# A change to a kernel

A Trainium2 kernel in Tile. Each change is traced through the code before it is run; then its result is given, and at the end why.

## The inputs

From the reference program:

~~~python
D_MODEL = 1024
BATCH = 1
SEQ = 1024
DEPTH = 1
DEC_BATCH = 8
DEC_SEQ = 16
PAST_LEN = 1024
CHUNK = 64
N_PAST_CHUNKS = 8
BAND = (N_PAST_CHUNKS + 1) * CHUNK
HEAD_DIM = 64
ATT_W = D_MODEL // 2
N_HEADS = ATT_W // HEAD_DIM
CONV_CH = D_MODEL - ATT_W
N_CONV_GROUPS = CONV_CH // HEAD_DIM
MIX_W = ATT_W + CONV_CH
PROJ_W = 3 * ATT_W + 3 * CONV_CH
CONV_W = 3
REL_CLIP = 128
D_FF = ((8 * D_MODEL // 3 + 127) // 128) * 128
EPS = 1e-6
NEG_INF = -1e30
SCALE = HEAD_DIM ** -0.5
kernel_name = "hybrid_streaming_encoder_step"
_first_inputs = setup_inputs
_narrow_inputs = setup_inputs
~~~

The reference program's inputs, by name, type and shape:

~~~text
x_prompt: float32 [1, 1024, 1024]
x_sample: float32 [8, 16, 1024]
cache_attn_k: float32 [1, 8, 512, 8, 64]
cache_attn_v: float32 [1, 8, 512, 8, 64]
state_mix_conv: float32 [1, 8, 2, 512]
state_ffn_conv: float32 [1, 8, 2, 5632]
ln1: float32 [1, 1024]
w_in: float32 [1, 1024, 3072]
rel_table: float32 [1, 8, 257]
conv_w: float32 [1, 3, 512]
attn_g: float32 [1, 512]
conv_g: float32 [1, 512]
w_out: float32 [1, 1024, 1024]
ln2: float32 [1, 1024]
w_up: float32 [1, 1024, 5632]
fconv_w: float32 [1, 3, 5632]
fconv_b: float32 [1, 5632]
w_down: float32 [1, 2816, 1024]
final_norm: float32 [1024]
~~~

## The kernel

This version passes the check below. Parts that the changes do not touch are left out, as marked.

~~~python
from collections import deque
from contextlib import ExitStack
import numpy as np
import concourse.bass as bass
import concourse.tile as tile
from concourse import mybir
from concourse._compat import with_exitstack
F32 = mybir.dt.float32
R32 = mybir.dt.float32r
AF = mybir.ActivationFunctionType
ALU = mybir.AluOpType
P = 128
D = 1024
KT = 8
NB = 3
BT = 384
TOK = 1152
SEQ = 1024
NS = 8
TS = 16
NF = 22
PAIRS = 4
PAST = 512
NK = PAST + TS
EXT = 2 + SEQ + NS * (TS + 2)
CV = EXT - 2
EPS = 1e-6
NEG = -1e30
C_ID, C_ONE, C_IND, C_ST, C_SM, C_SC, C_END = 0, 128, 129, 161, 289, 293, 294
def ext_parts(t, b):
    if b < 2:
        return [((0, BT), t[:, 2 + b * BT : 2 + (b + 1) * BT])]
    smp = t[:, 2 + SEQ :].rearrange("p (s w) -> p s w", w=TS + 2)
    return [((0, 256), t[:, 2 + 768 : 2 + SEQ]), ((256, 384), smp[:, :, 2 : TS + 2])]
def conv_parts(t, b):
    if b < 2:
        return [((0, BT), t[:, b * BT : (b + 1) * BT])]
    smp = t[:, 2 + SEQ : 2 + SEQ + NS * (TS + 2)].rearrange("p (s w) -> p s w", w=TS + 2)
    return [((0, 256), t[:, 768:SEQ]), ((256, 384), smp[:, :, 0:TS])]
def like(ap, ref):
    if len(ref.shape) == 3:
        return ap.rearrange("p (s t) -> p s t", t=TS)
    return ap
@with_exitstack
def body(ctx: ExitStack, tc: tile.TileContext, A: dict):
    nc = tc.nc
    PSUM = bass.MemoryType.PSUM
    act, vec, pool, pe, sync = nc.scalar, nc.vector, nc.gpsimd, nc.tensor, nc.sync
    cp = ctx.enter_context(tc.tile_pool(name="cp", bufs=1))
    wp = ctx.enter_context(tc.tile_pool(name="wp", bufs=2))
    hp = ctx.enter_context(tc.tile_pool(name="hp", bufs=5))
    pa = ctx.enter_context(tc.tile_pool(name="pa", bufs=4, space=PSUM))
    dp = ctx.enter_context(tc.tile_pool(name="dp", bufs=1, space=bass.MemoryType.DRAM))
    x2d = [dp.tile([P, TOK], F32, name=f"x2d{c}", tag=f"x2d{c}") for c in range(KT)]
    cst = cp.tile([P, C_END], F32, name="cst")
    vecs = cp.tile([P, 36], F32, name="vecs")
    cw = cp.tile([P, 4, 3], F32, name="cw")
    chist = cp.tile([P, 4, NS, 2], F32, name="chist")
    cpst = cp.tile([P, 4, 2], F32, name="cpst")
    fw = cp.tile([P, 2 * NF, 4], F32, name="fw")
    RB = cp.tile([P, TOK], F32, name="RB")
    RT = cp.tile([P, 9], F32, name="RT")
    selr = cp.tile([P, P], R32, name="selr")
    ident = cst[:, C_ID : C_ID + P]
    selc = cst[:, C_SC : C_SC + 1]
    allone = cp.tile([P, P], F32, name="allone")
    pool.memset(allone, 1.0)
    ind = cst[:, C_IND : C_IND + 32]
    selt = [cst[:, C_ST + 64 * h : C_ST + 64 * h + 64] for h in range(2)]
    smask = cst[:, C_SM : C_SM + 4]
    ln1, ln2, fing = vecs[:, 0:8], vecs[:, 8:16], vecs[:, 16:24]
    again, cgain = vecs[:, 24:28], vecs[:, 28:32]
    def bank(name):
        return pa.tile([P, 512], F32, tag="a", name=name)
    def load_w(src, wh=None, wl=None):
        wr = wp.tile([P, 1024], F32, tag="wr", name="wr")
        sync.dma_start(wr, src)
        if wh is None:
            wh = wp.tile([P, 1024], R32, tag="wh", name="wh")
            wl = wp.tile([P, 1024], R32, tag="wl", name="wl")
        act.activation(wh, wr, AF.Copy)
        vec.tensor_tensor(wl, wr, wh.bitcast(F32), ALU.subtract)
        return wh, wl
    def mm3(ps, lh, ll, rh, rl, start, stop):
        pe.matmul(ps, lh, rh, start=start, stop=False)
        pe.matmul(ps, lh, rl, start=False, stop=False)
        pe.matmul(ps, ll, rh, start=False, stop=stop)
    def unit(w, H, L, b, ks=range(KT), ps=None):
        wh, wl = w
        ps = bank("pu")[:, :BT] if ps is None else ps
        for k in ks:
            c = slice(k * P, (k + 1) * P)
            bs = slice(b * BT, (b + 1) * BT)
            mm3(ps, wh[:, c], wl[:, c], H(k)[:, bs], L(k)[:, bs], k == 0, k == KT - 1)
        return ps
    def rsqrt(tp, ve, out, npart=P, tag="h", width=BT, bufs=4):
        r = tp.tile([P, width], F32, tag=tag, name="rsr", bufs=bufs)[:npart, : ve.shape[1]]
        t = tp.tile([P, width], F32, tag=tag, name="rst", bufs=bufs)[:npart, : ve.shape[1]]
        act.activation(r, ve, AF.Sqrt)
        vec.reciprocal(r, r)
        vec.tensor_tensor(t, r, r, ALU.mult)
        vec.scalar_tensor_tensor(t, t, -0.5, ve, ALU.mult, ALU.mult)
        vec.scalar_tensor_tensor(out, t, 1.5, r, ALU.add, ALU.mult)
    def rstd_of(tp, rows, weight, rt, bank):
        n = len(rows)
        ps = bank("rs")
        for t, row in enumerate(rows):
            pe.matmul(ps[:, t : t + 1], row, weight, start=True, stop=True)
        ve = tp.tile([P, 9], F32, tag="rv", name="ve", bufs=4)[:, :n]
        vec.tensor_scalar(ve, ps[:, :n], EPS, None, ALU.add)
        rsqrt(tp, ve, rt, tag="rv", width=9, bufs=4)
        for lo in range(0, n, 3):
            ps = bank("rb")
            for t in range(lo, lo + 3):
                d = tp.tile([P, P], F32, tag="s", name="rd", bufs=4)
                vec.tensor_scalar(d, allone, rt[:, t : t + 1], None, ALU.mult)
                pe.matmul(ps[:, (t - lo) * P : (t - lo + 1) * P], d, ident, start=True, stop=True)
            yield lo // 3, ps[:, :BT]
    def block_rstd(tp, part, sq, rt, bank):
        st = bank("st")
        for k in range(KT):
            c = slice(32 * (k % 4), 32 * (k % 4) + 32)
            pe.matmul(st[c, :BT], allone[:, :32], sq(k), start=k < 4, stop=k >= 4)
        act.activation(part, st[:, :BT], AF.Copy)
        rows = [part[:, t * P : (t + 1) * P] for t in range(3)]
        ((_, ps),) = rstd_of(tp, rows, selc, rt, bank)
        return ps
    XH = [hp.tile([P, 4, TOK], R32, tag="H", name=f"XH{i}") for i in range(2)]
    XL = [hp.tile([P, 4, TOK], R32, tag="H", name=f"XL{i}") for i in range(2)]
    def xh(k):
        return XH[k // 4][:, k % 4]
    def xl(k):
        return XL[k // 4][:, k % 4]
    AR = hp.tile([P, 4, TOK], F32, tag="H", name="AR")
    with ExitStack() as s2:
        p2a = s2.enter_context(tc.tile_pool(name="p2a", bufs=1))
        p2 = s2.enter_context(tc.tile_pool(name="p2", bufs=1))
        pst = s2.enter_context(tc.tile_pool(name="pst", bufs=1, space=PSUM))
        def big(dt=F32, name="t"):
            return p2.tile([P, EXT], dt, tag="t", name=name, bufs=3)
        def small(name, dt=F32):
            return p2.tile([P, BT], dt, tag="h", name=name, bufs=4)
        def scrap(name):
            return p2.tile([P, P], F32, tag="s", name=name, bufs=4)
        def half(name):
            return p2.tile([P, 9 * 256], F32, tag="V2", name=name, bufs=2)
        def load_x(b):
            xr = [p2a.tile([P, 2, BT], F32, tag="k4", name="xr", bufs=6) for _ in range(4)]
            for q in range(4):
                sync.dma_start(xr[q], A["x"][b, :, 2 * q : 2 * q + 2])
            return xr
        def split_x(b, xr):
            bs = slice(b * BT, (b + 1) * BT)
            for k in range(KT):
# ... lines 155 to 159 left out
            for q in range(4):
                act.activation(xr[q], xr[q], AF.Square)
        def rstd_x(b, xr):
            ps = block_rstd(p2, small("rp"), lambda k: xr[k // 2][:, k % 2], RT[:, 3 * b : 3 * b + 3], wide)
            vec.tensor_copy(RB[:, b * BT : (b + 1) * BT], ps)
        def wide(name):
            return pst.tile([P, 1024], F32, tag="T" if name == "rs" else "S", name=name)
        def group_norm(src, gain):
            st = bank("pg")
            for b in range(NB):
                sq = small("gsq")
                act.activation(sq, src[:, b * BT : (b + 1) * BT], AF.Square)
                pe.matmul(st[32 * b : 32 * b + 32, :BT], ind, sq, start=True, stop=True)
            ve = small("gve")
            vec.tensor_scalar(ve[:96], st[:96, :BT], EPS, None, ALU.add)
            y = small("gy")
            rsqrt(p2, ve[:96], y[:96], 96)
            yh, yl = small("yh", R32), small("yl", R32)
            act.activation(yh[:96], y[:96], AF.Copy)
            vec.tensor_tensor(yl[:96], y[:96], yh[:96].bitcast(F32), ALU.subtract)
            def rest():
                for b in range(NB):
                    ex = bank("pe")[:, :BT]
                    rs = slice(32 * b, 32 * b + 32)
                    pe.matmul(ex, selr[rs], yh[rs], start=True, stop=False)
                    pe.matmul(ex, selr[rs], yl[rs], start=False, stop=True)
                    v = src[:, b * BT : (b + 1) * BT]
                    vec.scalar_tensor_tensor(v, v, gain, ex, ALU.mult, ALU.mult)
            return rest
        VH = {}
        def v_tile(hf, w, tt):
            ps = bank("pv")[:, :256]
            for k in range(KT):
                wh, wl = w[k // 4]
                ks = slice((k % 4) * 256, (k % 4 + 1) * 256)
                xs = slice(tt * P, (tt + 1) * P)
                pe.matmul(ps, xh(k)[:, xs], wh[:, ks], start=k == 0, stop=False)
                pe.matmul(ps, xl(k)[:, xs], wh[:, ks], start=False, stop=False)
                pe.matmul(ps, xh(k)[:, xs], wl[:, ks], start=False, stop=k == KT - 1)
            act.activation(VH[hf][:, tt * 256 : (tt + 1) * 256], ps, AF.Copy, scale=RT[:, tt : tt + 1])
        def v_done(hf):
            v = VH[hf].rearrange("p (t c) -> p t c", t=9)
            pool.dma_start(A["vout"][:, :, hf * 256 : (hf + 1) * 256], v[:, 4:9])
            pool.tensor_copy(VS[:, hf * 256 : (hf + 1) * 256], v[:, 8])
        def v_half(hf):
            w = [load_w(A["wv"][hf, q]) for q in range(2)]
            VH[hf] = half(f"VH{hf}")
            for tt in range(9):
                v_tile(hf, w, tt)
                if tt == 8:
                    v_done(hf)
                yield
        NQ = p2.tile([P, PAIRS, P], F32, name="NQ")
        NKt = p2.tile([P, PAIRS, P], F32, name="NKt")
        VS = p2.tile([P, 512], F32, name="VS")
        QK = {}
        def q_block(w, QF, b, ps=None):
            ps = unit(w, xh, xl, b) if ps is None else ps
            bs = slice(b * BT, (b + 1) * BT)
            vec.scalar_tensor_tensor(QF[:, bs], ps, 0.125, RB[:, bs], ALU.mult, ALU.mult)
        def k_block(w, KF, b, ps=None):
            ps = unit(w, xh, xl, b) if ps is None else ps
            bs = slice(b * BT, (b + 1) * BT)
            vec.tensor_tensor(KF[:, bs], ps, RB[:, bs], ALU.mult)
        def qk_done(g, QF, KF):
            pool.dma_start(A["kout"][g], KF[:, 512:TOK])
            pool.tensor_copy(NQ[:, g], QF[:, SEQ:TOK])
            pool.tensor_copy(NKt[:, g], KF[:, SEQ:TOK])
            QK[g] = QF, KF
        def project_qk(g):
            wq = load_w(A["win"][g])
            QF = big(name="QF")
            for b in range(NB):
                q_block(wq, QF, b)
                yield
            wk = load_w(A["win"][4 + g])
            KF = big(name="KF")
            for b in range(NB):
                k_block(wk, KF, b)
                if b == NB - 1:
                    qk_done(g, QF, KF)
                yield
        def stacks(QF, KF, hd):
            own = slice(64 * hd, 64 * hd + 64)
            oth = slice(64 - 64 * hd, 128 - 64 * hd)
            QS, KH, KL = (p2a.tile([P, SEQ], R32, tag="k4", name=n, bufs=6) for n in ("QS", "KH", "KL"))
# ... lines 246 to 252 left out
        def load_bias(h):
            bt = p2a.tile([P, 640], F32, tag="P", name="bt", bufs=6)
            sync.dma_start(bt, A["tab"][h])
            pool.memset(bt[0:64, 576:640], NEG)
            pool.memset(bt[64:128, 0:64], NEG)
            return bt
        def softmax(S, bias, n, halves):
            SC = p2a.tile([P, 640], F32, tag="P", name="SC", bufs=6)
            nl = p2.tile([P, 2], F32, tag="nl", name="nl", bufs=4)
# ... lines 262 to 275 left out
        def prompt_front(i, st, bt):
            QS, KH, KL = st
            kt0 = max(0, i - 4)
            n = (i - kt0 + 1) * P
            S = pst.tile([P, 1024], F32, tag="S", name="S")
            q = QS[:, i * P : (i + 1) * P]
            parts = [(0, 0, n)] if n <= 512 else [(0, 0, 320), (512, 320, 320)]
            for dst, off, w in parts:
                ks = slice(kt0 * P + off, kt0 * P + off + w)
                pe.matmul(S[:, dst : dst + w], q, KH[:, ks], start=True, stop=False)
                pe.matmul(S[:, dst : dst + w], q, KL[:, ks], start=False, stop=True)
            SC, l = softmax(S, bt[:, 640 - n : 640], n, n > 512)
            pool.tensor_scalar(SC[:, :n], SC[:, :n], l, 0.0, ALU.mult, ALU.add)
            return SC, kt0, n // P
        def prompt_back(SC, n):
            T = pst.tile([P, 1024], F32, tag="T", name="T")
            for c in range(n):
                pe.transpose(T[:, c * P : (c + 1) * P], SC[:, c * P : (c + 1) * P], ident)
            act.activation(SC[:, : n * P], T[:, : n * P], AF.Copy)
        def prompt_pv(h, i, pt):
            O = bank("po")
# ... lines 297 to 310 left out
        def load_kc(g, j):
            KC = []
            for q in range(2):
                kc = p2a.tile([P, 2, NK], F32, tag="k4", name="KC", bufs=6)
                for s in range(2):
                    sync.dma_start(kc[:, s, :PAST], A["kc"][g, 4 * j + 2 * q + s])
                    t0 = (4 * j + 2 * q + s) * TS
                    pool.tensor_copy(kc[:, s, PAST:], NKt[:, g, t0 : t0 + TS])
                KC.append(kc)
            return KC
        def load_vc(g, j):
            VC = []
            for q in range(2):
                vc = p2a.tile([P, 2, 4, P], F32, tag="k4", name="VC", bufs=6)
                for s in range(2):
                    sync.dma_start(vc[:, s], A["vc"][g, 4 * j + 2 * q + s])
                VC.append(vc)
            return VC
        def load_sb(g):
            SB = p2a.tile([P, 640], F32, tag="P", name="SB", bufs=6)
            for s in range(4):
                for hd in range(2):
                    r0 = 32 * s + 16 * hd
                    sync.dma_start(SB[r0 : r0 + 16, :NK], A["tab"][2 * g + hd, 0:TS, :NK])
            return SB
        def sample_front(g, j, SB, KC):
# ... lines 337 to 340 left out
            for hd in range(2):
                rs = slice(64 * hd, 64 * hd + 64)
                pool.tensor_copy(
                    qb[rs, :, 16 * hd : 16 * hd + 16],
                    NQ[rs, g, j * 64 : j * 64 + 64].rearrange("p (s t) -> p s t", t=TS),
                )
            S = pst.tile([P, 1024], F32, tag="S", name="S")
# ... lines 348 to 360 left out
        def sample_t(SC, np_):
            T = pst.tile([P, 1024], F32, tag="T", name="T")
            for c in range(4):
                pe.transpose(T[:, c * P : (c + 1) * P], SC[:, c * P : (c + 1) * P], ident)
            pe.transpose(T[:, 512:640], np_.rearrange("p s t -> p (s t)"), ident)
            act.activation(SC, T[:, :640], AF.Copy)
        def sample_pv(g, j, PT, l, VC):
            O = bank("pso")
            for c in range(4):
                for s in range(4):
                    pe.matmul(
                        O[32 * s : 32 * s + 32, :P],
                        PT[:, c * P + 32 * s : c * P + 32 * s + 32],
                        VC[s // 2][:, s % 2, c],
                        start=c == 0,
                        stop=False,
                    )
            pe.matmul(O[:, :P], PT[:, 512:640], VS[:, g * P : (g + 1) * P], start=False, stop=True)
            om = scrap("om")
            vec.tensor_scalar(om, O[:, :P], l, None, ALU.mult)
            return om
        def sample_out(g, j, om):
            O2 = bank("pso2")
            for hd in range(2):
                rs = slice(64 * hd, 64 * hd + 64)
                pe.matmul(O2[rs, :64], om[:, rs], selt[hd], start=True, stop=True)
            act.activation(AR[:, g, SEQ + 64 * j : SEQ + 64 * j + 64], O2[:, :64], AF.Copy)
        ZH = {}
        def mixer(j):
            wc = load_w(A["win"][12 + j])
            cf = big(name="cf")
            for b in range(NB):
                ps = unit(wc, xh, xl, b)
                bs = slice(b * BT, (b + 1) * BT)
                vec.tensor_tensor(cf[:, bs], ps, RB[:, bs], ALU.mult)
                yield
            wu = load_w(A["win"][16 + j])
            ext = big(name="ext")
            pool.memset(ext[:, 0:2], 0.0)
            smp = ext[:, 2 + SEQ :].rearrange("p (s w) -> p s w", w=TS + 2)
            pool.tensor_copy(smp[:, :, 0:2], chist[:, j])
            for b in range(NB):
                ps = unit(wu, xh, xl, b)
                bs = slice(b * BT, (b + 1) * BT)
                hu = small("hu")
                vec.tensor_tensor(hu, ps, RB[:, bs], ALU.mult)
                for (lo, hi), dst in ext_parts(ext, b):
                    vec.tensor_tensor(dst, like(hu[:, lo:hi], dst), like(cf[:, b * BT + lo : b * BT + hi], dst), ALU.mult)
                yield
            pool.tensor_copy(cpst[:, j], ext[:, SEQ : SEQ + 2])
            pool.tensor_copy(chist[:, j], smp[:, :, TS : TS + 2])
            cv = big(name="cv")
            act.activation(cv[:, :CV], ext[:, 0:CV], AF.Copy, scale=cw[:, j, 0:1])
            for i in (1, 2):
                vec.scalar_tensor_tensor(cv[:, :CV], ext[:, i : i + CV], cw[:, j, i : i + 1], cv[:, :CV], ALU.mult, ALU.add)
            wb = load_w(A["win"][8 + j])
            if j % 2 == 0:
                ZH[j // 2] = half(f"ZH{j // 2}")
            z = ZH[j // 2][:, (j % 2) * TOK : (j % 2 + 1) * TOK]
            for b in range(NB):
                ps = unit(wb, xh, xl, b)
                bs = slice(b * BT, (b + 1) * BT)
                zb = small("zb")
                vec.tensor_tensor(zb, ps, RB[:, bs], ALU.mult)
                for (lo, hi), c in conv_parts(cv, b):
                    vec.tensor_tensor(like(z[:, b * BT + lo : b * BT + hi], c), like(zb[:, lo:hi], c), c, ALU.mult)
                yield
            defer(1, lambda: defer(3, group_norm(z, cgain[:, j : j + 1])))
        fillers, later = deque(), []
        def defer(n, f):
            later.append([n, f])
        def fill(n):
            while n > 0 and fillers:
                try:
                    next(fillers[0])
                except StopIteration:
                    fillers.popleft()
                    continue
                n -= 1
                for e in later:
                    e[0] -= 1
                for e in [e for e in later if e[0] <= 0]:
                    later.remove(e)
                    e[1]()
        def drain():
            while fillers:
                fill(1)
# ... lines 448 to 450 left out
        xr = load_x(0)
        wk = load_w(A["win"][4])
        split_x(0, xr)
        QF, KF = big(name="QF"), big(name="KF")
        for b in range(NB):
# ... lines 456 to 462 left out
            k_block(wk, KF, b, pk)
            xr = nxt
        qk_done(0, QF, KF)
        sel = scrap("sel")
        pool.dma_start(sel, A["sel"])
        vec.tensor_copy(selr, sel)
        pool.dma_start(cw, A["cw"])
        pool.dma_start(chist, A["chist"])
        pool.dma_start(fw, A["fw"])
        plan = [(v_half(0), 9, 4), (project_qk(1), 6, 14), (v_half(1), 9, 22), (project_qk(2), 6, 30), (project_qk(3), 6, 46)]
        fillers.extend(f for f, _, _ in plan)
        due, at, t0 = [0.0], 0, 0
        for _, n, t in plan:
            due += [at + n * (x + 1) / (t - t0) for x in range(t - t0)]
            at, t0 = at + n, t
        while len(due) <= 54:
            due.append(float(at))
        while len(due) <= 64:
            due.append(due[-1] + 1.0)
        done = 0
        fill(3)
        done = 3
        st, bt = {}, {}
        for h in range(2):
            st[h] = stacks(*QK[0], h)
            bt[h] = load_bias(h)
        flow = [(h, i) for h in range(8) for i in range(8)]
        pair, prev = [], None
        def finish(prev):
            h, i, p = prev
            prompt_back(p[0], p[2])
            pair.append(p)
        for t, (h, i) in enumerate(flow):
            if i == 6 and 1 <= h < 7:
                st[h + 1] = stacks(*QK[(h + 1) // 2], (h + 1) % 2)
                bt[h + 1] = load_bias(h + 1)
            cur = (h, i, prompt_front(i, st[h], bt[h]))
            if prev is not None:
                finish(prev)
            if t == 54:
                fillers.extend([mixer(0), mixer(1), mixer(2), mixer(3)])
            n = max(0, int(due[t + 1]) - done)
            fill(n)
            done += n
            if len(pair) == 2:
                prompt_pv(prev[0], prev[1] - 1, pair)
                pair.clear()
            prev = cur
        finish(prev)
        fill(1)
        prompt_pv(7, 6, pair)
        order = [(g, j) for g in range(PAIRS) for j in range(2)]
        SB = {0: load_sb(0)}
        KC, VC = {order[0]: load_kc(*order[0])}, {order[0]: load_vc(*order[0])}
        for n, (g, j) in enumerate(order):
            if j == 0 and g + 1 < PAIRS:
                SB[g + 1] = load_sb(g + 1)
            if n + 1 < len(order):
                KC[order[n + 1]] = load_kc(*order[n + 1])
            SC, l, np_ = sample_front(g, j, SB[g], KC[g, j])
            fill(1)
            sample_t(SC, np_)
            fill(1 if n % 2 else 0)
            om = sample_pv(g, j, SC, l, VC[g, j])
            if n + 1 < len(order):
                VC[order[n + 1]] = load_vc(*order[n + 1])
            fill(1 if n == 7 else 0)
            sample_out(g, j, om)
            if j == 1:
                defer(1, lambda g=g: defer(2, group_norm(AR[:, g], again[:, g : g + 1])))
        drain()
        MH, ML = ([hp.tile([P, 4, TOK], R32, tag="H", name=n) for _ in range(2)] for n in ("MH", "ML"))
        def run_later():
            now, later[:] = [f for _, f in later], []
            for f in now:
                f()
        def mh(k):
            return MH[k // 4][:, k % 4]
        def ml(k):
            return ML[k // 4][:, k % 4]
        def split_m(k, parts=1):
            src = AR[:, k] if k < 4 else ZH[(k - 4) // 2][:, (k % 2) * TOK : (k % 2 + 1) * TOK]
            for p in range(parts):
                ps = slice(p * TOK // parts, (p + 1) * TOK // parts)
                act.activation(mh(k)[:, ps], src[:, ps], AF.Copy)
                vec.tensor_tensor(ml(k)[:, ps], src[:, ps], mh(k)[:, ps].bitcast(F32), ALU.subtract)
        split_m(0, 3)
        wo = [load_w(A["wout"][c]) for c in range(2)]
        run_later()
        early = {}
        for k in range(1, 7):
            split_m(k)
        for c, b in ((0, 0), (0, 1), (0, 2)):
            early[c, b] = unit(wo[c], mh, ml, b, range(7))
        run_later()
        assert not later
        split_m(7, 3)
        for (c, b), ps in early.items():
            unit(wo[c], mh, ml, b, [7], ps)
        pool.dma_start(A["cpout"], cpst)
        pool.dma_start(A["csout"], chist)
    ctx2 = ctx.enter_context(ExitStack())
    hq = ctx2.enter_context(tc.tile_pool(name="hq", bufs=3, reuse_waits="tile"))
    p3 = ctx2.enter_context(tc.tile_pool(name="p3", bufs=1, reuse_waits="tile"))
    pb = ctx2.enter_context(tc.tile_pool(name="pb", bufs=4, space=PSUM, reuse_waits="tile"))
    flip = [0]
    def bank(name):
        flip[0] ^= 1
        return (pa if flip[0] else pb).tile([P, 512], F32, tag="a", name=name)
    def big3(name, dt=F32):
        return p3.tile([P, EXT], dt, tag="t", name=name, bufs=4)
    H2 = [q.tile([P, 4, TOK], R32, tag="H", name=f"H2{n}") for n, q in enumerate((hq, hq, hq, hp))]
    H2H, H2L = H2[0::2], H2[1::2]
    def h2h(k):
        return H2H[k // 4][:, k % 4]
    def h2l(k):
        return H2L[k // 4][:, k % 4]
    sqa = big3("sqa")
    for c in range(KT):
        w = wo[c] if c < 2 else load_w(A["wout"][c])
        x2 = big3("x2")
        sync.dma_start(x2[:, :TOK].rearrange("p (b t) -> p b t", b=NB), A["x"][:, :, c].rearrange("b p t -> p b t"))
        for b in range(NB):
            ps = early[c, b] if (c, b) in early else unit(w, mh, ml, b)
            bs = slice(b * BT, (b + 1) * BT)
            vec.tensor_tensor(x2[:, bs], ps, x2[:, bs], ALU.add)
        pool.dma_start(x2d[c], x2[:, :TOK])
        for bs in [slice(0, TOK)] if c < KT - 1 else [slice(b * BT, (b + 1) * BT) for b in range(NB)]:
            act.activation(h2h(c)[:, bs], x2[:, bs], AF.Copy, scale=ln2[:, c : c + 1])
# ... lines 592 to 600 left out
    ACC = [hp.tile([P, 4, TOK], F32, tag="H", name=f"ACC{i}") for i in range(2)]
    for c in range(KT):
        sync.dma_start(ACC[c // 4][:, c % 4], x2d[c])
    fhist = p3.tile([P, 2 * NF, NS, 2], F32, tag="fhist", name="fhist")
    fpst = p3.tile([P, 2 * NF, 2], F32, tag="fpst", name="fpst")
    sync.dma_start(fhist, A["fhist"])
    U0, U1 = (hp.tile([P, 4 * TOK], R32, tag="H", name=f"U{i}") for i in range(2))
    AHL = [(u[:, o : o + TOK], u[:, o + TOK : o + 2 * TOK]) for u, o in ((U0, 0), (U0, 2 * TOK), (U1, 0))]
    W1 = p3.tile([P, 2048], R32, name="W1")
    WD = [(u[:, o : o + 1024], u[:, o + 1024 : o + 2048]) for u, o in ((U1, 2 * TOK), (W1, 0))]
    def spread_rstd2():
        rows = [sqa[:, t * P : (t + 1) * P] for t in range(9)]
        for b, ps in rstd_of(p3, rows, cst[:, C_ONE : C_ONE + 1], RT, bank):
            vec.tensor_copy(RB[:, b * BT : (b + 1) * BT], ps)
    def up_tile(n, between=None):
        w = load_w(A["wup"][n])
        ext = big3("fe")
        pool.memset(ext[:, 0:2], 0.0)
        smp = ext[:, 2 + SEQ :].rearrange("p (s w) -> p s w", w=TS + 2)
        pool.tensor_copy(smp[:, :, 0:2], fhist[:, n])
        pss = []
        if between is not None:
            pss = [unit(w, h2h, h2l, b) for b in range(NB)]
            between()
        for b in range(NB):
            ps = pss[b] if pss else unit(w, h2h, h2l, b)
            for (lo, hi), dst in ext_parts(ext, b):
                vec.tensor_tensor(dst, like(ps[:, lo:hi], dst), like(RB[:, b * BT + lo : b * BT + hi], dst), ALU.mult)
        pool.tensor_copy(fpst[:, n], ext[:, SEQ : SEQ + 2])
        pool.tensor_copy(fhist[:, n], smp[:, :, TS : TS + 2])
        cv = big3("fc")
        act.activation(cv[:, :CV], ext[:, 0:CV], AF.Identity, scale=fw[:, n, 0:1], bias=fw[:, n, 3:4])
        for i in (1, 2):
            vec.scalar_tensor_tensor(cv[:, :CV], ext[:, i : i + CV], fw[:, n, i : i + 1], cv[:, :CV], ALU.mult, ALU.add)
        return cv
    def act_tile(f, dst):
        ga = up_tile(f, spread_rstd2 if f == 0 else None)
        act.activation(ga[:, :CV], ga[:, :CV], AF.Silu)
        va = up_tile(NF + f)
        m = va
        vec.tensor_tensor(m[:, :SEQ], ga[:, :SEQ], va[:, :SEQ], ALU.mult)
        gs, vs = (
            t[:, 2 + SEQ : 2 + SEQ + NS * (TS + 2)].rearrange("p (s w) -> p s w", w=TS + 2)[:, :, 0:TS] for t in (ga, va)
        )
        ms = p3.tile([P, P], F32, tag="s", name="ms", bufs=4)
        vec.tensor_tensor(ms.rearrange("p (s t) -> p s t", t=TS), gs, vs, ALU.mult)
        hi, lo = dst if dst is not None else (big3("ah", R32), big3("al", R32))
        for src, o, n in ((m, 0, SEQ), (ms, SEQ, P)):
            act.activation(hi[:, o : o + n], src[:, :n], AF.Copy)
            vec.tensor_tensor(lo[:, o : o + n], src[:, :n], hi[:, o : o + n].bitcast(F32), ALU.subtract)
        return hi, lo
    def down(acts, wd, units):
        for c, b in units:
            ps = bank("pd")[:, :BT]
            bs = slice(b * BT, (b + 1) * BT)
            for n, ((hi, lo), w) in enumerate(zip(acts, wd)):
                cs = slice(c * P, (c + 1) * P)
                mm3(ps, w[0][:, cs], w[1][:, cs], hi[:, bs], lo[:, bs], n == 0, n == len(acts) - 1)
            av = ACC[c // 4][:, c % 4, bs]
            vec.tensor_tensor(av, ps, av, ALU.add)
    every = [(c, b) for c in range(KT) for b in range(NB)]
    prev = None
# ... lines 663 to 670 left out
        prev = [a0, a1], [load_w(A["wdn"][f + n], *(() if last else WD[n])) for n in range(2)]
    def final(b):
        bs = slice(b * BT, (b + 1) * BT)
        sq = hq.tile([P, KT, BT], F32, tag="H", name="sq3")
        for c in range(KT):
            act.activation(sq[:, c], ACC[c // 4][:, c % 4, bs], AF.Square)
        ps = block_rstd(p3, big3("rp")[:, :BT], lambda k: sq[:, k], RT[:, 3 * b : 3 * b + 3], bank)
        for c in range(KT):
            av = ACC[c // 4][:, c % 4, bs]
            vec.scalar_tensor_tensor(av, av, fing[:, c : c + 1], ps, ALU.mult, ALU.mult)
            if c % 2:
                sync.dma_start(A["y"][b, :, c - 1 : c + 1], ACC[c // 4][:, c % 4 - 1 : c % 4 + 1, bs])
    for b in range(NB):
        units = [(c, b) for c in range(KT)]
        down(*prev, units[:3])
        if b:
            final(b - 1)
        down(*prev, units[3:])
    final(NB - 1)
    sync.dma_start(A["fpout"], fpst)
    sync.dma_start(A["fsout"], fhist)
def kernel(**inputs):
    import concourse.bacc as bacc
# ... lines 694 to 698 left out
    def col_tiles(w):
        return w.reshape(KT, P, -1, P).transpose(2, 1, 0, 3).reshape(-1, P, KT * P)
    cst = np.zeros((P, C_END), f32)
    r = np.arange(P)
    cst[:, C_ID : C_ID + P] = np.eye(P)
    cst[:, C_ONE] = 1.0 / D
    cst[::32, C_SC] = 1.0 / D
    cst[:64, C_IND : C_IND + 16] = 1.0 / 64
    cst[64:, C_IND + 16 : C_IND + 32] = 1.0 / 64
    sel = np.zeros((P, P), f32)
    sel[::32, :64] = 1.0
    sel[16::32, 64:] = 1.0
    for h in range(2):
        own = (r[:, None] // 16 % 2) == h
        cst[:, C_ST + 64 * h : C_ST + 64 * h + 64] = own & ((r[:, None] // 32 * 16 + r[:, None] % 16) == np.arange(64))
    cst[:, C_SM : C_SM + 4] = (r[:, None] // 32) == np.arange(4)[None, :]
    def feat(v):
        return v.reshape(-1, P).T
# ... lines 717 to 727 left out
        "win": col_tiles(i["w_in"][0][:, cols]),
# ... lines 729 to 743 left out
    outs = {
        "y": (NB, P, KT, BT),
        "kout": (PAIRS, P, 640),
        "vout": (P, 5, 512),
        "cpout": (P, 4, 2),
        "csout": (P, 4, NS, 2),
# ... lines 750 to 754 left out
    A = {}
    for k, v in ins.items():
        A[k] = nc.dram_tensor("in_" + k, v.shape, mybir.dt.from_np(v.dtype), kind="ExternalInput").ap()
    for k, s in outs.items():
        A[k] = nc.dram_tensor("out_" + k, s, F32, kind="ExternalOutput").ap()
# ... lines 760 to 782 left out
~~~

## The check

Each version is built for the chip and then run in the instruction-level simulator with its race detector on. The run must end, and the outputs must be finite and agree with the reference within bounds. A version can fail by a data race, a semaphore race, a deadlock, NaN or inf, wrong values, a read of memory that it has not written, or a refusal by the build. The simulator fills memory that was never written with NaN and refuses most reads of bytes that still belong to an earlier tile. Tile gives a tile its slot at its first write; tiles of one tag take their slots in the order in which the code first writes them, while other ready work may be reordered; a deadlock over slots is found when the kernel is built.

## Change 1, to the kernel above

~~~diff
--- before.py
+++ after.py
@@ -13,6 +13,7 @@
 D = 1024
 KT = 8
 NB = 3
+GT = 288
 BT = 384
 TOK = 1152
 SEQ = 1024
@@ -26,7 +27,10 @@
 CV = EXT - 2
 EPS = 1e-6
 NEG = -1e30
-C_ID, C_ONE, C_IND, C_ST, C_SM, C_SC, C_END = 0, 128, 129, 161, 289, 293, 294
+C_ID, C_ONE, C_IND, C_SM, C_SC, C_END = 0, 128, 129, 193, 197, 198
+SFILL = (2, 2, 2, 2, 2, 2, 2, 2)
+def PLAN(v, qk, mx):
+    return [(v, 0, 9, 4), (qk, 1, 6, 14), (v, 1, 9, 22), (qk, 2, 6, 30), (mx, 0, 9, 40), (qk, 3, 6, 46), (mx, 1, 9, 62)]
 def ext_parts(t, b):
     if b < 2:
         return [((0, BT), t[:, 2 + b * BT : 2 + (b + 1) * BT])]
@@ -57,16 +61,14 @@
     cw = cp.tile([P, 4, 3], F32, name="cw")
     chist = cp.tile([P, 4, NS, 2], F32, name="chist")
     cpst = cp.tile([P, 4, 2], F32, name="cpst")
-    fw = cp.tile([P, 2 * NF, 4], F32, name="fw")
     RB = cp.tile([P, TOK], F32, name="RB")
     RT = cp.tile([P, 9], F32, name="RT")
-    selr = cp.tile([P, P], R32, name="selr")
+    selr = cp.tile([P, 2, P], R32, name="selr")
     ident = cst[:, C_ID : C_ID + P]
     selc = cst[:, C_SC : C_SC + 1]
-    allone = cp.tile([P, P], F32, name="allone")
+    allone = cp.tile([P, 32], F32, name="allone")
     pool.memset(allone, 1.0)
-    ind = cst[:, C_IND : C_IND + 32]
-    selt = [cst[:, C_ST + 64 * h : C_ST + 64 * h + 64] for h in range(2)]
+    ind = [cst[:, C_IND + 32 * n : C_IND + 32 * n + 32] for n in range(2)]
     smask = cst[:, C_SM : C_SM + 4]
     ln1, ln2, fing = vecs[:, 0:8], vecs[:, 8:16], vecs[:, 16:24]
     again, cgain = vecs[:, 24:28], vecs[:, 28:32]
@@ -93,14 +95,16 @@
             bs = slice(b * BT, (b + 1) * BT)
             mm3(ps, wh[:, c], wl[:, c], H(k)[:, bs], L(k)[:, bs], k == 0, k == KT - 1)
         return ps
-    def rsqrt(tp, ve, out, npart=P, tag="h", width=BT, bufs=4):
+    def rsqrt(tp, ve, out=None, npart=P, tag="h", width=BT, bufs=3):
         r = tp.tile([P, width], F32, tag=tag, name="rsr", bufs=bufs)[:npart, : ve.shape[1]]
         t = tp.tile([P, width], F32, tag=tag, name="rst", bufs=bufs)[:npart, : ve.shape[1]]
         act.activation(r, ve, AF.Sqrt)
         vec.reciprocal(r, r)
         vec.tensor_tensor(t, r, r, ALU.mult)
         vec.scalar_tensor_tensor(t, t, -0.5, ve, ALU.mult, ALU.mult)
+        out = r if out is None else out
         vec.scalar_tensor_tensor(out, t, 1.5, r, ALU.add, ALU.mult)
+        return out
     def rstd_of(tp, rows, weight, rt, bank):
         n = len(rows)
         ps = bank("rs")
@@ -112,15 +116,15 @@
         for lo in range(0, n, 3):
             ps = bank("rb")
             for t in range(lo, lo + 3):
-                d = tp.tile([P, P], F32, tag="s", name="rd", bufs=4)
-                vec.tensor_scalar(d, allone, rt[:, t : t + 1], None, ALU.mult)
+                d = tp.tile([P, P], F32, tag="s", name="rd", bufs=3)
+                vec.tensor_scalar(d, ident, 0.0, rt[:, t : t + 1], ALU.mult, ALU.add)
                 pe.matmul(ps[:, (t - lo) * P : (t - lo + 1) * P], d, ident, start=True, stop=True)
             yield lo // 3, ps[:, :BT]
     def block_rstd(tp, part, sq, rt, bank):
         st = bank("st")
         for k in range(KT):
             c = slice(32 * (k % 4), 32 * (k % 4) + 32)
-            pe.matmul(st[c, :BT], allone[:, :32], sq(k), start=k < 4, stop=k >= 4)
+            pe.matmul(st[c, :BT], allone, sq(k), start=k < 4, stop=k >= 4)
         act.activation(part, st[:, :BT], AF.Copy)
         rows = [part[:, t * P : (t + 1) * P] for t in range(3)]
         ((_, ps),) = rstd_of(tp, rows, selc, rt, bank)
@@ -137,11 +141,11 @@
         p2 = s2.enter_context(tc.tile_pool(name="p2", bufs=1))
         pst = s2.enter_context(tc.tile_pool(name="pst", bufs=1, space=PSUM))
         def big(dt=F32, name="t"):
-            return p2.tile([P, EXT], dt, tag="t", name=name, bufs=3)
+            return p2.tile([P, EXT], dt, tag="t", name=name, bufs=4)
         def small(name, dt=F32):
-            return p2.tile([P, BT], dt, tag="h", name=name, bufs=4)
+            return p2.tile([P, BT], dt, tag="h", name=name, bufs=3)
         def scrap(name):
-            return p2.tile([P, P], F32, tag="s", name=name, bufs=4)
+            return p2.tile([P, P], F32, tag="s", name=name, bufs=3)
         def half(name):
             return p2.tile([P, 9 * 256], F32, tag="V2", name=name, bufs=2)
         def load_x(b):
@@ -164,28 +168,35 @@
             vec.tensor_copy(RB[:, b * BT : (b + 1) * BT], ps)
         def wide(name):
             return pst.tile([P, 1024], F32, tag="T" if name == "rs" else "S", name=name)
-        def group_norm(src, gain):
+        def group_norm(srcs, gains):
             st = bank("pg")
-            for b in range(NB):
-                sq = small("gsq")
-                act.activation(sq, src[:, b * BT : (b + 1) * BT], AF.Square)
-                pe.matmul(st[32 * b : 32 * b + 32, :BT], ind, sq, start=True, stop=True)
-            ve = small("gve")
-            vec.tensor_scalar(ve[:96], st[:96, :BT], EPS, None, ALU.add)
-            y = small("gy")
-            rsqrt(p2, ve[:96], y[:96], 96)
-            yh, yl = small("yh", R32), small("yl", R32)
-            act.activation(yh[:96], y[:96], AF.Copy)
-            vec.tensor_tensor(yl[:96], y[:96], yh[:96].bitcast(F32), ALU.subtract)
+            for n, src in enumerate(srcs):
+                for b in range(4):
+                    sq = small("gsq")[:, :GT]
+                    act.activation(sq, src[:, b * GT : (b + 1) * GT], AF.Square)
+                    pe.matmul(st[32 * b : 32 * b + 32, :GT], ind[n], sq, start=n == 0, stop=n == 1)
+            ve = small("gve")[:, :GT]
+            vec.tensor_scalar(ve, st[:, :GT], EPS, None, ALU.add)
+            y = rsqrt(p2, ve)
+            yh, yl = small("yh", R32)[:, :GT], small("yl", R32)[:, :GT]
+            act.activation(yh, y, AF.Copy)
+            vec.tensor_tensor(yl, y, yh.bitcast(F32), ALU.subtract)
             def rest():
-                for b in range(NB):
-                    ex = bank("pe")[:, :BT]
-                    rs = slice(32 * b, 32 * b + 32)
-                    pe.matmul(ex, selr[rs], yh[rs], start=True, stop=False)
-                    pe.matmul(ex, selr[rs], yl[rs], start=False, stop=True)
-                    v = src[:, b * BT : (b + 1) * BT]
-                    vec.scalar_tensor_tensor(v, v, gain, ex, ALU.mult, ALU.mult)
+                for n, (src, gain) in enumerate(zip(srcs, gains)):
+                    for b in range(4):
+                        ex = bank("pe")[:, :GT]
+                        rs = slice(32 * b, 32 * b + 32)
+                        pe.matmul(ex, selr[rs, n], yh[rs], start=True, stop=False)
+                        pe.matmul(ex, selr[rs, n], yl[rs], start=False, stop=True)
+                        v = src[:, b * GT : (b + 1) * GT]
+                        vec.scalar_tensor_tensor(v, v, gain, ex, ALU.mult, ALU.mult)
             return rest
+        def norm_pair(kind, n):
+            if kind == "a":
+                srcs, gains = [AR[:, 2 * n + m] for m in range(2)], again
+            else:
+                srcs, gains = [ZH[n][:, m * TOK : (m + 1) * TOK] for m in range(2)], cgain
+            defer(1, lambda: defer(3, group_norm(srcs, [gains[:, 2 * n + m : 2 * n + m + 1] for m in range(2)])))
         VH = {}
         def v_tile(hf, w, tt):
             ps = bank("pv")[:, :256]
@@ -209,7 +220,6 @@
                 if tt == 8:
                     v_done(hf)
                 yield
-        NQ = p2.tile([P, PAIRS, P], F32, name="NQ")
         NKt = p2.tile([P, PAIRS, P], F32, name="NKt")
         VS = p2.tile([P, 512], F32, name="VS")
         QK = {}
@@ -223,7 +233,7 @@
             vec.tensor_tensor(KF[:, bs], ps, RB[:, bs], ALU.mult)
         def qk_done(g, QF, KF):
             pool.dma_start(A["kout"][g], KF[:, 512:TOK])
-            pool.tensor_copy(NQ[:, g], QF[:, SEQ:TOK])
+            pool.tensor_copy(AR[:, g, SEQ:TOK], QF[:, SEQ:TOK])
             pool.tensor_copy(NKt[:, g], KF[:, SEQ:TOK])
             QK[g] = QF, KF
         def project_qk(g):
@@ -342,7 +352,7 @@
                 rs = slice(64 * hd, 64 * hd + 64)
                 pool.tensor_copy(
                     qb[rs, :, 16 * hd : 16 * hd + 16],
-                    NQ[rs, g, j * 64 : j * 64 + 64].rearrange("p (s t) -> p s t", t=TS),
+                    AR[rs, g, SEQ + j * 64 : SEQ + j * 64 + 64].rearrange("p (s t) -> p s t", t=TS),
                 )
             S = pst.tile([P, 1024], F32, tag="S", name="S")
             for hf in range(2):
@@ -381,31 +391,31 @@
             return om
         def sample_out(g, j, om):
             O2 = bank("pso2")
+            pick = ident.rearrange("p (s h t) -> p s h t", s=4, h=2)
             for hd in range(2):
                 rs = slice(64 * hd, 64 * hd + 64)
-                pe.matmul(O2[rs, :64], om[:, rs], selt[hd], start=True, stop=True)
+                pe.matmul(O2[rs, :64].rearrange("p (s t) -> p s t", s=4), om[:, rs], pick[:, :, hd], start=True, stop=True)
             act.activation(AR[:, g, SEQ + 64 * j : SEQ + 64 * j + 64], O2[:, :64], AF.Copy)
         ZH = {}
         def mixer(j):
             wc = load_w(A["win"][12 + j])
-            cf = big(name="cf")
-            for b in range(NB):
-                ps = unit(wc, xh, xl, b)
-                bs = slice(b * BT, (b + 1) * BT)
-                vec.tensor_tensor(cf[:, bs], ps, RB[:, bs], ALU.mult)
-                yield
-            wu = load_w(A["win"][16 + j])
             ext = big(name="ext")
             pool.memset(ext[:, 0:2], 0.0)
             smp = ext[:, 2 + SEQ :].rearrange("p (s w) -> p s w", w=TS + 2)
             pool.tensor_copy(smp[:, :, 0:2], chist[:, j])
             for b in range(NB):
+                ps = unit(wc, xh, xl, b)
+                for (lo, hi), dst in ext_parts(ext, b):
+                    rb = RB[:, b * BT + lo : b * BT + hi]
+                    vec.tensor_tensor(dst, like(ps[:, lo:hi], dst), like(rb, dst), ALU.mult)
+                yield
+            wu = load_w(A["win"][16 + j])
+            for b in range(NB):
                 ps = unit(wu, xh, xl, b)
-                bs = slice(b * BT, (b + 1) * BT)
                 hu = small("hu")
-                vec.tensor_tensor(hu, ps, RB[:, bs], ALU.mult)
+                vec.tensor_tensor(hu, ps, RB[:, b * BT : (b + 1) * BT], ALU.mult)
                 for (lo, hi), dst in ext_parts(ext, b):
-                    vec.tensor_tensor(dst, like(hu[:, lo:hi], dst), like(cf[:, b * BT + lo : b * BT + hi], dst), ALU.mult)
+                    vec.tensor_tensor(dst, like(hu[:, lo:hi], dst), dst, ALU.mult)
                 yield
             pool.tensor_copy(cpst[:, j], ext[:, SEQ : SEQ + 2])
             pool.tensor_copy(chist[:, j], smp[:, :, TS : TS + 2])
@@ -425,7 +435,8 @@
                 for (lo, hi), c in conv_parts(cv, b):
                     vec.tensor_tensor(like(z[:, b * BT + lo : b * BT + hi], c), like(zb[:, lo:hi], c), c, ALU.mult)
                 yield
-            defer(1, lambda: defer(3, group_norm(z, cgain[:, j : j + 1])))
+            if j % 2:
+                norm_pair("z", j // 2)
         fillers, later = deque(), []
         def defer(n, f):
             later.append([n, f])
@@ -463,23 +474,18 @@
             k_block(wk, KF, b, pk)
             xr = nxt
         qk_done(0, QF, KF)
-        sel = scrap("sel")
+        sel = small("sel")[:, : 2 * P].rearrange("p (n c) -> p n c", n=2)
         pool.dma_start(sel, A["sel"])
         vec.tensor_copy(selr, sel)
         pool.dma_start(cw, A["cw"])
         pool.dma_start(chist, A["chist"])
-        pool.dma_start(fw, A["fw"])
-        plan = [(v_half(0), 9, 4), (project_qk(1), 6, 14), (v_half(1), 9, 22), (project_qk(2), 6, 30), (project_qk(3), 6, 46)]
+        plan = [(f(n), k, t) for f, n, k, t in PLAN(v_half, project_qk, mixer)]
         fillers.extend(f for f, _, _ in plan)
         due, at, t0 = [0.0], 0, 0
         for _, n, t in plan:
             due += [at + n * (x + 1) / (t - t0) for x in range(t - t0)]
             at, t0 = at + n, t
-        while len(due) <= 54:
-            due.append(float(at))
-        while len(due) <= 64:
-            due.append(due[-1] + 1.0)
-        done = 0
+        due += [float(at)] * 64
         fill(3)
         done = 3
         st, bt = {}, {}
@@ -499,8 +505,6 @@
             cur = (h, i, prompt_front(i, st[h], bt[h]))
             if prev is not None:
                 finish(prev)
-            if t == 54:
-                fillers.extend([mixer(0), mixer(1), mixer(2), mixer(3)])
             n = max(0, int(due[t + 1]) - done)
             fill(n)
             done += n
@@ -509,11 +513,13 @@
                 pair.clear()
             prev = cur
         finish(prev)
+        fillers.extend([mixer(2), mixer(3)])
         fill(1)
         prompt_pv(7, 6, pair)
         order = [(g, j) for g in range(PAIRS) for j in range(2)]
         SB = {0: load_sb(0)}
         KC, VC = {order[0]: load_kc(*order[0])}, {order[0]: load_vc(*order[0])}
+        outs = []
         for n, (g, j) in enumerate(order):
             if j == 0 and g + 1 < PAIRS:
                 SB[g + 1] = load_sb(g + 1)
@@ -522,14 +528,17 @@
             SC, l, np_ = sample_front(g, j, SB[g], KC[g, j])
             fill(1)
             sample_t(SC, np_)
-            fill(1 if n % 2 else 0)
-            om = sample_pv(g, j, SC, l, VC[g, j])
+            if outs:
+                sample_out(*outs.pop())
+                if n in (4, 8):
+                    norm_pair("a", n // 4 - 1)
+            fill(SFILL[n] - 1)
+            outs.append((g, j, sample_pv(g, j, SC, l, VC[g, j])))
             if n + 1 < len(order):
                 VC[order[n + 1]] = load_vc(*order[n + 1])
-            fill(1 if n == 7 else 0)
-            sample_out(g, j, om)
-            if j == 1:
-                defer(1, lambda g=g: defer(2, group_norm(AR[:, g], again[:, g : g + 1])))
+        fill(1)
+        sample_out(*outs.pop())
+        norm_pair("a", 1)
         drain()
         MH, ML = ([hp.tile([P, 4, TOK], R32, tag="H", name=n) for _ in range(2)] for n in ("MH", "ML"))
         def run_later():
@@ -549,18 +558,15 @@
         split_m(0, 3)
         wo = [load_w(A["wout"][c]) for c in range(2)]
         run_later()
-        early = {}
-        for k in range(1, 7):
+        for k in (1, 4, 5):
             split_m(k)
-        for c, b in ((0, 0), (0, 1), (0, 2)):
-            early[c, b] = unit(wo[c], mh, ml, b, range(7))
+        ready = {(0, b): unit(wo[0], mh, ml, b, (0, 1, 4, 5)) for b in range(NB)}
         run_later()
         assert not later
-        split_m(7, 3)
-        for (c, b), ps in early.items():
-            unit(wo[c], mh, ml, b, [7], ps)
-        pool.dma_start(A["cpout"], cpst)
-        pool.dma_start(A["csout"], chist)
+        for k in (2, 3, 6, 7):
+            split_m(k, 3)
+        for (c, b), ps in ready.items():
+            unit(wo[c], mh, ml, b, (2, 3, 6, 7), ps)
     ctx2 = ctx.enter_context(ExitStack())
     hq = ctx2.enter_context(tc.tile_pool(name="hq", bufs=3, reuse_waits="tile"))
     p3 = ctx2.enter_context(tc.tile_pool(name="p3", bufs=1, reuse_waits="tile"))
@@ -583,7 +589,7 @@
         x2 = big3("x2")
         sync.dma_start(x2[:, :TOK].rearrange("p (b t) -> p b t", b=NB), A["x"][:, :, c].rearrange("b p t -> p b t"))
         for b in range(NB):
-            ps = early[c, b] if (c, b) in early else unit(w, mh, ml, b)
+            ps = ready[c, b] if (c, b) in ready else unit(w, mh, ml, b)
             bs = slice(b * BT, (b + 1) * BT)
             vec.tensor_tensor(x2[:, bs], ps, x2[:, bs], ALU.add)
         pool.dma_start(x2d[c], x2[:, :TOK])
@@ -604,6 +610,8 @@
     fhist = p3.tile([P, 2 * NF, NS, 2], F32, tag="fhist", name="fhist")
     fpst = p3.tile([P, 2 * NF, 2], F32, tag="fpst", name="fpst")
     sync.dma_start(fhist, A["fhist"])
+    fw = p3.tile([P, 2 * NF, 4], F32, name="fw")
+    sync.dma_start(fw, A["fw"])
     U0, U1 = (hp.tile([P, 4 * TOK], R32, tag="H", name=f"U{i}") for i in range(2))
     AHL = [(u[:, o : o + TOK], u[:, o + TOK : o + 2 * TOK]) for u, o in ((U0, 0), (U0, 2 * TOK), (U1, 0))]
     W1 = p3.tile([P, 2048], R32, name="W1")
@@ -642,7 +650,7 @@
         gs, vs = (
             t[:, 2 + SEQ : 2 + SEQ + NS * (TS + 2)].rearrange("p (s w) -> p s w", w=TS + 2)[:, :, 0:TS] for t in (ga, va)
         )
-        ms = p3.tile([P, P], F32, tag="s", name="ms", bufs=4)
+        ms = p3.tile([P, P], F32, tag="s", name="ms", bufs=3)
         vec.tensor_tensor(ms.rearrange("p (s t) -> p s t", t=TS), gs, vs, ALU.mult)
         hi, lo = dst if dst is not None else (big3("ah", R32), big3("al", R32))
         for src, o, n in ((m, 0, SEQ), (ms, SEQ, P)):
@@ -703,14 +711,12 @@
     cst[:, C_ID : C_ID + P] = np.eye(P)
     cst[:, C_ONE] = 1.0 / D
     cst[::32, C_SC] = 1.0 / D
-    cst[:64, C_IND : C_IND + 16] = 1.0 / 64
-    cst[64:, C_IND + 16 : C_IND + 32] = 1.0 / 64
-    sel = np.zeros((P, P), f32)
-    sel[::32, :64] = 1.0
-    sel[16::32, 64:] = 1.0
-    for h in range(2):
-        own = (r[:, None] // 16 % 2) == h
-        cst[:, C_ST + 64 * h : C_ST + 64 * h + 64] = own & ((r[:, None] // 32 * 16 + r[:, None] % 16) == np.arange(64))
+    for n in range(4):
+        c = C_IND + 48 * (n // 2) + 8 * (n % 2)
+        cst[64 * (n % 2) : 64 * (n % 2) + 64, c : c + 8] = 1.0 / 64
+    sel = np.zeros((P, 2, P), f32)
+    for n in range(4):
+        sel[8 * n :: 32, n // 2, 64 * (n % 2) : 64 * (n % 2) + 64] = 1.0
     cst[:, C_SM : C_SM + 4] = (r[:, None] // 32) == np.arange(4)[None, :]
     def feat(v):
         return v.reshape(-1, P).T
~~~

### Trace

1. The hunks in order.
   - Constants: GT=288, C_END 294→198, SFILL, PLAN.
   - Pool `cp`: `fw` leaves, `selr` becomes [P,2,P], `allone` [P,32], `ind` a list of two, `selt` gone.
   - `rsqrt` returns `r`; tags "h" and "s" go 4→3; `rd` is built from `ident`; `big` tag "t" goes 3→4.
   - `group_norm` takes pairs of sources in four blocks of 288; `norm_pair` is new.
   - `NQ` is replaced by `AR[:, g, SEQ:TOK]`; `sample_out` uses a strided `ident`; `mixer` drops `cf`.
   - `sel` load, plan, sample loop with a delayed `sample_out`, reordered `split_m`; two output DMAs are removed.
   - `fw` moves to `p3`; host `cst` and `sel` are rebuilt.

2. Space. Per partition: `big` +4704 (4680 padded to a multiple of 32), `NQ` −2048, "h" −1536, "s" −512, `fw` −704, `selr` +512, `cst` −384, `allone` −384. The sum is −352 bytes in the first phase. In the `p3` phase, `cp` is −960, `fw` +704 and "s" −512, so −768. Both phases shrink.

3. Do the norm constants match? Host column `C_IND + 48*(n//2) + 8*(n%2)` gives 0, 8, 48, 56. Hence `ind[0]` owns output rows 0–15 of each 32-row block and `ind[1]` rows 16–31. For n=3 the mean of features 64–127 of source 1 lands in row 32b+24, and `sel[24::32, 1, 64:128]` picks it. The four blocks cover 4·288=1152=TOK. Values agree.

4. Accumulation in `st`: first all four b with `start=True` for n=0, then n=1 with `start=False`. The Trainium skill's PSUM page says that a first-flag matmul clears bits over its bank and the quadrants written. Output blocks are one quadrant each, so block b=3 does not clear b=0. All 128 rows are written before `ve` reads `st[:, :GT]`. Closed.

5. `rd`: `ident` times 0.0 plus `rt` gives `rt` in every column, since `ident` is finite. One immediate and one [P,1] pointer are ordinary scalar operands. `allone` as [P,32] matches its only remaining use. In `rsqrt`, the final write to `r` reads `r` at the same elements.

6. `sample_out`: `pick[:, :, hd]` is [128,4,16], column 32s+16hd+t of the identity, sent to output column 16s+t. That is the old `selt`. Output is 64 fp32 columns, within one bank.

7. `AR` as holder of the queries. `qk_done(g)` writes columns 1024–1151. `sample_front(g, j)` reads its 64 columns; `sample_out(g, j)` overwrites those 64 one trip later. For (0,0) the overwrite comes at n=1, after its read at n=0, and (0,1) reads the other half. `prompt_pv`'s write lines are left out, partly; its calls cover the prompt tokens. At n=4 the pop finishes (1,1), so `norm_pair("a", 0)` sees groups 0 and 1 complete. n=8 never occurs; the call after the loop covers pair 1.

8. Plan counts: 9+6+9+6+9+6+9=54. `due[14]`=15 finishes qk(1) before `stacks` at t=14; `due[30]`=30 finishes qk(2) before t=30; `due[46]`=45 finishes qk(3) before t=46. `due` has 63+64 entries, enough for index 64. The tail fills are 1+16+1=18, mixers 2 and 3 exactly.

9. Slots of "t": QF0, KF0, QF1, KF1, then QF2, KF2, then mixer 0's `ext`, `cv`. QF1/KF1 are last read at t=22 (h=3 stacks), before `ext` is first written around t=30. QF3 follows t=40 and QF2 is last read at t=38. "V2": ZH0 is first written near t=38; heads 0–3, which use VH0, finish their products by t=32. ZH1 is written in mixer 2 after its first six units, past `prompt_pv(7, 6)`. No cycle.

10. Slots of "h" with three. Inside one norm `ve`, `r`, `t` fill three; `yh` follows `ve`'s release and `yl` follows `t`'s. Can the tail lock? The first `run_later` starts a-pair 1 and z-pair 1: `yh_a`, `yl_a` stay held, `ve_z` has the third, and `r_z` waits for `rest_a`. `rest_a` is later in the code, but needs no "h" tile. Its `ex` needs a PSUM slot: three are held by `ready`, and the fourth is freed once `ve_z` has read `st`. `ready` needs only k=0,1,4,5, all normalised. So `rest_a` can be scheduled ahead as ready work, and the wait resolves if the scheduler passes the blocked write. That leaves a small chance of a deadlock.

11. Slots of "s": `om` of the previous trip, plus whatever `sample_front` allocates. Its allocation lines are left out, so this stays unjudged.

12. `mixer`: `ext` gets wc·RB, then is multiplied in place by `hu`; all 1170 columns are written (two by memset, sixteen by history). `ready`: `unit` with (0,1,4,5) starts at k=0, and (2,3,6,7) stops at k=7; three banks held of four. `fw` is loaded into `p3` before `up_tile` reads it, and nothing earlier in the printed code needs it.

13. The removed pair. The old code had `pool.dma_start(A["cpout"], cpst)` and `pool.dma_start(A["csout"], chist)` after the split of k=7. The new tail ends at `unit(wo[c], mh, ml, b, (2, 3, 6, 7), ps)`. Is either store added elsewhere? The added lines hold only two new-place DMAs, `sync.dma_start(fw, A["fw"])` and the loads in unchanged form; none names `cpout` or `csout`. No other printed line stores them, and the ranges left out are unchanged.

14. What are those outputs then? `outs` still declares `"cpout": (P, 4, 2)` and `"csout": (P, 4, NS, 2)`, and each is made an ExternalOutput. `mixer` still fills `cpst` and `chist` in SBUF, but nothing carries them to DRAM. Memory never written holds NaN, so both outputs come back as NaN when checked for finiteness. No instruction in the kernel reads them, so no in-kernel read of unwritten memory is refused.

15. Weighing. The arithmetic, the query move and the slot orders hold on the printed lines. The lost stores of the two convolution states fail on every schedule and end in NaN outputs. Above them in time stands only the possible slot deadlock of step 10, which has a way out. A fill other than NaN for output DRAM would turn the same fault into wrong values.

Verdict before the run: it produces NaN or inf (chance of passing: 5 in 100).

### Result

The version produced NaN or inf.

~~~text
output 0 (1, 1024, 1024): relative error 2.355e-06 (under 2e-2 is asked for); farthest at (0, 439, 465): -0.08834430575370789 for -0.08830831199884415
output 1 (8, 16, 1024): relative error 2.397e-06 (under 2e-2 is asked for); farthest at (2, 6, 649): -0.3652476370334625 for -0.36520713567733765
output 2 (1, 1, 512, 8, 64): relative error 4.393e-07 (under 2e-2 is asked for); farthest at (0, 0, 71, 1, 49): 2.022523880004883 for 2.022520065307617
output 3 (1, 1, 512, 8, 64): relative error 4.398e-07 (under 2e-2 is asked for); farthest at (0, 0, 474, 7, 54): -3.1584906578063965 for -3.1584863662719727
output 4 (1, 1, 2, 512): relative error nan (under 2e-2 is asked for); farthest at (0, 0, 0, 0): nan for -1.1908466815948486; 1024 of 1024 elements are not finite
output 5 (1, 1, 2, 5632): relative error 1.907e-06 (under 2e-2 is asked for); farthest at (0, 0, 0, 1480): 1.395067572593689 for 1.3950430154800415
output 6 (1, 8, 16, 8, 64): relative error 4.396e-07 (under 2e-2 is asked for); farthest at (0, 1, 8, 0, 38): 1.0270111560821533 for 1.0270079374313354
output 7 (1, 8, 16, 8, 64): relative error 4.381e-07 (under 2e-2 is asked for); farthest at (0, 5, 5, 6, 46): 3.365013360977173 for 3.365016460418701
output 8 (1, 8, 2, 512): relative error nan (under 2e-2 is asked for); farthest at (0, 0, 0, 0): nan for -0.6827265024185181; 8192 of 8192 elements are not finite
output 9 (1, 8, 2, 5632): relative error 1.945e-06 (under 2e-2 is asked for); farthest at (0, 5, 0, 1849): 0.3963548243045807 for 0.396376371383667
~~~

## Trying a fix

Steps 13 and 14 found this fault. Output 4, with 1024 of 1024 elements not finite, is `cpout`; output 8, with 8192 of 8192, is `csout`. Their sizes are 128·4·2 and 128·4·8·2. The repair has to supply both stores after the last `mixer`, while `cpst` and `chist` are complete.

~~~diff
--- before.py
+++ after.py
@@ -568,4 +568,6 @@
         for (c, b), ps in ready.items():
             unit(wo[c], mh, ml, b, (2, 3, 6, 7), ps)
+        pool.dma_start(A["cpout"], cpst)
+        pool.dma_start(A["csout"], chist)
     ctx2 = ctx.enter_context(ExitStack())
     hq = ctx2.enter_context(tc.tile_pool(name="hq", bufs=3, reuse_waits="tile"))
~~~

The two stores stand where the earlier version had them, after `drain()` has run every mixer, so each reads a fully written tile and Tile makes it wait for the `pool.tensor_copy` writes. They take no slot and no space, since `cpst` and `chist` live in `cp`. The other eight outputs already agree and the run ended, so no slot deadlock is hidden. What remains is a small risk of a race reported over the added DMAs. Chance of passing: 96 in 100.

The patched version passed the check.

The run confirms that the two missing stores were the whole fault in the simulator: with them, all ten outputs pass, with three "h" slots kept. The patched version was not run on a chip. The patch cures the fault and gives up no part of the change but the removal of these two stores. Directly after `drain()` would serve as well, since every mixer has finished there. The run does not test any hunk of the change alone.

## Why change 1 failed

The deciding rule comes from the code: in this kernel a declared output gets only what a DMA stores in it. The NaN fill comes from the check's description. A chip would be harmed too, since both states would return whatever the output memory held; its values there are not run. In the first kernel the same two stores protected these outputs.

The trace in hindsight. The forecast of NaN was right. Steps 13 and 14 decided it, by the real cause.

Step 13 is false in "only two new-place DMAs": change 1 adds exactly one DMA line, `sync.dma_start(fw, A["fw"])`. The conclusion that none stores `cpout` or `csout` stands.

Step 10's possible deadlock over the three "h" slots did not occur: the failing version was built and ran to its outputs, and the patched version passed with the same slots.

Steps 7 and 11 touched left-out lines of `prompt_pv` and `sample_front`. Step 11 stayed unjudged, and the build found no slot deadlock there.

To carry over. When a change removes or moves code, list every declared output and find the DMA that still stores it. A tile filled in SBUF proves nothing about its output in DRAM.
